# A change to a kernel

A Trainium2 kernel in raw Bass. Each change is traced through the code before it is run; then its result is given, and at the end why.

## The inputs

From the reference program:

~~~python
D_MODEL = 1024
BATCH = 1
SEQ = 512
DEPTH = 2
CHUNK = 64
N_META = 16
BLOCK_Q = 128
EPS = 1e-6
SB_HEADS = 8
SB_HEAD_DIM = D_MODEL // 16
SB_WIDTH = SB_HEADS * SB_HEAD_DIM
CONV_CH = D_MODEL // 2
CONV_K = 3
IN_COLS = 3 * SB_WIDTH + 3 * CONV_CH
POOL_WINDOWS = (2, 4, 8, 16)
POOL_CH = D_MODEL // len(POOL_WINDOWS)
PEER_HEADS = 8
PEER_NKEYS = 128
PEER_N = PEER_NKEYS * PEER_NKEYS
PEER_TOPK = 16
PEER_HALF = 128
PEER_TOKEN_BLOCK = 128
N_EVEN = (DEPTH + 1) // 2
N_ODD = DEPTH // 2
kernel_name = 'hybrid_stickbreak_conv_pool_peer_encoder'
_drawn_inputs = setup_inputs
def setup_inputs(seed: int = 0) -> dict:
    key = jax.random.key(seed)
    ks = jax.random.split(key, 16)
    f32 = jnp.float32
    nrm = lambda k, shape, scale: jax.random.normal(k, shape, f32) * scale
    gain = lambda k, shape: 1.0 + 0.02 * jax.random.normal(k, shape, f32)
    return {
        'x': nrm(ks[0], (BATCH, SEQ, D_MODEL), 1.0),
        'meta_tokens': nrm(ks[1], (N_META, D_MODEL), 1.0),
        'even_norm_g': gain(ks[2], (N_EVEN, D_MODEL)),
        'even_w_in': nrm(ks[3], (N_EVEN, D_MODEL, IN_COLS), D_MODEL ** -0.5),
        'even_q_norm_g': gain(ks[4], (N_EVEN, SB_HEAD_DIM)),
        'even_k_norm_g': gain(ks[5], (N_EVEN, SB_HEAD_DIM)),
        'even_conv_w': nrm(ks[6], (N_EVEN, CONV_K, CONV_CH), CONV_K ** -0.5),
        'even_w_out': nrm(ks[7], (N_EVEN, SB_WIDTH + CONV_CH, D_MODEL), (SB_WIDTH + CONV_CH) ** -0.5),
        'odd_norm_g': gain(ks[8], (N_ODD, D_MODEL)),
        'odd_pool_w': nrm(ks[9], (N_ODD, len(POOL_WINDOWS), POOL_CH, POOL_CH), POOL_CH ** -0.5),
        'odd_pool_scale': gain(ks[10], (N_ODD, D_MODEL)),
        'ffn_norm_g': gain(ks[11], (DEPTH, D_MODEL)),
        'peer_w_query': nrm(ks[12], (DEPTH, D_MODEL, PEER_HEADS * 2 * PEER_HALF), D_MODEL ** -0.5),
        'peer_sub_keys': nrm(ks[13], (DEPTH, 2, PEER_HEADS, PEER_NKEYS, PEER_HALF), PEER_HALF ** -0.5),
        'peer_u': nrm(ks[14], (DEPTH, PEER_N, D_MODEL), D_MODEL ** -0.5),
        'peer_v': nrm(ks[15], (DEPTH, PEER_N, D_MODEL), PEER_HEADS ** -0.5),
    }
def setup_inputs(seed=0):
    import zlib
    import numpy as np
    out = dict(_drawn_inputs(seed))
    spreads = {}
    factors = {'even_q_norm_g': 4.287,
     'even_k_norm_g': 3.897,
     'odd_norm_g': 10.816,
     'odd_pool_scale': 10.066,
     'ffn_norm_g': 2.998}
    for name, (base, spread) in spreads.items():
        noise = np.random.default_rng([zlib.crc32(name.encode()), seed]).standard_normal(out[name].shape)
        drawn = base * np.exp(spread * noise) if base else spread * noise
        out[name] = __import__('jax').numpy.asarray(drawn.astype(out[name].dtype))
    for name, factor in factors.items():
        out[name] = (out[name] * factor).astype(out[name].dtype)
    return out
~~~

## The kernel

This version passes the check below. Parts that the changes do not touch are left out, as marked.

~~~python
import itertools
import numpy as np
import concourse.bass as bass
from concourse import mybir
from contextlib import ExitStack
F32 = mybir.dt.float32
BF16 = mybir.dt.bfloat16
U32 = mybir.dt.uint32
ALU = mybir.AluOpType
ACT = mybir.ActivationFunctionType
AX = mybir.AxisListType
P = 128
D = 1024
KD = D // P
META = 16
SEQ = 512
XT = SEQ // P
TILES = XT + 1
HEADS = 8
DH = 64
# ... lines 21 to 24 left out
TOPK = 16
EXPERTS = NKEYS * NKEYS
CHUNK = 16
TILE_CHUNKS = P // CHUNK
PAIRS = TILE_CHUNKS // 2
TILE_ROWS = TILE_CHUNKS * CHUNK
# ... lines 31 to 36 stand in the diff
GELU_A = 2 * 0.7978845608028654
GELU_B = GELU_A * 0.044715
class Steps:
    def __init__(self, eng, sem, base=0):
        self.eng, self.sem, self.base, self.n = eng, sem, base, 0
    def did(self, ins):
        ins.then_inc(self.sem, 1)
        self.n += 1
    def settle(self):
        self.eng.wait_ge(self.sem, self.base + self.n)
def wait(eng, sem, value):
    if not (isinstance(value, int) and value <= 0):
        eng.wait_ge(sem, value)
def apart(eng):
    eng.nop(nofuse=True)
# ... lines 52 to 57 left out
class Place:
    def __init__(self, j, i):
        self.row = i if j is None else CHUNK + TILE_ROWS * j + i
        self.group = ORDER[self.row]
        before = [n for n in range(self.row) if ORDER[n] == self.group]
        self.uses = len(before)
        self.side = self.uses % 2
        self.dotted = before[-1] + 1 if self.uses > 0 else None
        self.summed = before[-2] + 1 if self.uses > 1 else None
# ... lines 67 to 74 left out
def program(nc, x, x_T, x_cat, meta_tokens, mixer_small, even_w_in, even_w_out, odd_norm_g, odd_pool_w, odd_pool_scale, ffn_norm_g, peer_w_query,
# ... lines 76 to 78 left out
    with ctx:
        def sem(name):
            return ctx.enter_context(nc.semaphore(name))
        def sb(name, shape, dt=F32, where=ctx):
            return where.enter_context(nc.sbuf_tensor(name, shape, dt))
        hres = sb("hres", [P, TILES, D])
        ident = sb("ident", [P, P])
        eps_col = sb("eps_col", [P, 1])
        ss = sb("ss", [P, TILES])
        rstd = sb("rstd", [P, TILES])
        nt_a = sb("newton_a", [P, 80])
        nt_b = sb("newton_b", [P, 80])
        psum = ctx.enter_context(nc.psum_tensor("psum", [P, 8, 512], F32))
# ... lines 92 to 126 left out
        idxT = sb("idxT", [P, 2 * P + META], U32)
        odd_g = sb("odd_g", [P, KD])
        pool_s = sb("pool_s", [P, D])
        pool_w = sb("pool_w", [P, 4, 2, 256])
# ... lines 131 to 137 stand in the diff
        hb = sb("hb", [P, D])
        hbT = sb("hbT", [P, KD, P])
        ffn_g = sb("ffn_g", [P, D])
        meta_hf = ring_early[0:META, 3, D:2 * D]
        meta_pf = prev[0:META, :]
# ... lines 143 to 159 left out
        soft = sb("soft", [P, P])
        soft_sum = sb("soft_sum", [P, HEADS])
        soft_r = sb("soft_r", [P, HEADS])
        gateT = sb("gateT", [P, 2 * P + META])
        idx_u = [sb(f"idx_u{i}", [P, CHUNK], U32) for i in range(2)]
        dot = [sb(f"dot{i}", [P, CHUNK]) for i in range(2)]
        weight = [sb(f"weight{i}", [P, CHUNK]) for i in range(2)]
        ga = sb("ga", [P, QUAD])
# ... lines 168 to 174 stand in the diff
        def pair_cells(at):
            return group(at.group)[:, D * at.side:D * at.side + 2 * D]
        def u_cell(at):
            return group(at.group)[:, D:2 * D]
        def v_cell(at):
# ... lines 180 to 186 stand in the diff
        s_x_T = [sem(f"x_T_loaded{q}") for q in range(4)]
# ... lines 188 to 230 left out
        s_proj = sem("out_projected")
# ... lines 232 to 239 left out
        s_hb = sem("hb_ready")
        s_hbT_ps = sem("hb_transposed")
        s_hbT = sem("hbT_copied")
        s_hd = sem("hb_kept_for_dots")
# ... lines 244 to 260 left out
        s_pstep = sem("first_tile_gate_step")
        s_idx = sem("tile_routed")
        s_pool = sem("pool_step")
        s_psq = sem("pool_squares_step")
        s_pguess = sem("pool_rstd_guessed")
        s_hf = sem("pool_input_ready")
        s_dT_ps = sem("pool_differences_ready")
        s_dT = sem("pool_differences_copied")
        s_prev = sem("previous_rows_kept")
        s_py = sem("pool_multiplied")
        s_padd = sem("pool_added")
        s_idx_u = sem("u_indices_staged")
        s_ring = [sem(f"rows_landed{i}") for i in range(RING)]
        s_meta_rows = sem("meta_rows_repeated")
        s_dot = sem("token_dotted")
# ... lines 276 to 278 left out
        s_gexp = sem("gelu_exponential_ready")
# ... lines 280 to 286 stand in the diff
        Z_HEAD = (1, 400, 16)
# ... lines 288 to 312 left out
        META_ROWS = hres[0:META, XT, :]
# ... lines 314 to 378 left out
        def mixer_constants(pool):
# ... lines 380 to 406 left out
            c.did(nc.gpsimd.affine_select(out=ident_b[:, :], in_=ident_b[:, :], compare_op=ALU.not_equal, fill=1.0,
                                          base=0, pattern=[[-1, P]], channel_multiplier=1))
            return c.n
        MIXER_CONSTANTS = 21
        def expert_constants(pool):
# ... lines 412 to 415 left out
            c = Steps(pool, s_setup)
# ... lines 417 to 422 stand in the diff
                                          compare_op=ALU.not_equal, fill=1.0, base=0,
                                          pattern=[[0, P // META], [-1, META]], channel_multiplier=1))
            for e in range(2):
                c.did(nc.gpsimd.affine_select(out=sel[:, e, :], in_=sel[:, e, :], compare_op=ALU.not_equal, fill=1.0,
                                              base=META * e, pattern=[[-1, P]], channel_multiplier=1))
            for i in range(P // META):
# ... lines 429 to 440 stand in the diff
            c.did(nc.gpsimd.memset(prev[:, :], 0.0))
# ... lines 442 to 612 left out
        PROJECTED = [XT] + list(range(XT))
# ... lines 614 to 848 left out
        def norm_scalar(act, job, n, src):
# ... lines 850 to 855 left out
            nc.scalar.activation(rstd[0:n, 0:1], ss[0:n, 0:1], ACT.Ln, scale=1.0 / D, bias=eps_col[0:n, :]).then_inc(s_hsq, 1)
            act.wait_ge(s_hsq, 2 * job + 2)
            nc.scalar.activation(rstd[0:n, 0:1], rstd[0:n, 0:1], ACT.Exp, scale=-0.5).then_inc(s_hguess, 1)
        def transposed_scalar(act, job, n):
            act.wait_ge(s_hbT_ps, job + 1)
            for half in range(2):
                nc.scalar.copy(hbT[:, 4 * half:4 * half + 4, 0:n],
                               (FA, FB)[half][:, 0:4 * n].rearrange("p (k n) -> p k n", k=4)).then_inc(s_hbT, 1)
        def norm_vector(dve, job, n, src, layer):
            dve.wait_ge(s_hguess, job + 1)
            newton(dve, Steps(dve, s_hnewton, (NEWTON + 1) * job), rstd[0:n, 0:1], ss[0:n, 0:1], D, rstd[0:n, 0:1], s_hnewton)
# ... lines 867 to 890 stand in the diff
            pe.wait_ge(s_wq, 16 * KD * (layer + 1))
            if isinstance(job, int) and job == 2:
                pe.wait_ge(s_read, first_piece(2))
            elif not isinstance(job, int) or job > 2:
                pe.wait_ge(s_routed, first_piece(job) + 1)
# ... lines 896 to 902 stand in the diff
            for k in range(k0, k1):
                ins = nc.tensor.matmul(dst[0:n, :], hbT[:, k, 0:n], wq[:, k, bass.ts(s, 512)],
                                       start=(k == 0), stop=(k == KD - 1))
            if k1 == KD:
                ins.then_inc(s_q_ps, 1)
        def query_scalar(act, piece, n, src):
            act.wait_ge(s_q_ps, piece + 1)
            nc.scalar.copy(q_sb[0:n, :], src[0:n, :]).then_inc(s_q, 1)
# ... lines 911 to 1050 left out
            def number():
                c.settle()
                nc.vector.scalar_tensor_tensor(out=top_i[r, bass.ts(s, 2 * TOPK)], in0=ia[r, :, :].rearrange("p a b -> p (a b)"),
                                               scalar=float(NKEYS), in1=ib[r, :, :].rearrange("p a b -> p (a b)"),
                                               op0=ALU.mult, op1=ALU.add).then_inc(s_routed, 1)
                dve.wait_ge(s_routed, piece + 2)
                assert c.n == TOPK_STEPS and e.n == 8, c.n
# ... lines 1058 to 1071 left out
        def piece_exponentials(act, s):
            act.wait_ge(s_plog, s + 1)
            c = slice(2 * TOPK * s, 2 * TOPK * s + 2 * TOPK)
            nc.scalar.activation(soft[:, c], soft[:, c], ACT.Exp).then_inc(s_pexp, 1)
# ... lines 1076 to 1088 left out
        def logits_vector(dve, job, n, heads=HEADS):
# ... lines 1090 to 1094 left out
        def gates_vector(dve, job, n, heads=HEADS):
# ... lines 1096 to 1103 left out
            nc.vector.tensor_tensor(s3, s3, soft_r[r, 0:heads].unsqueeze(2).to_broadcast([n, heads, TOPK]), ALU.mult).then_inc(s_gate, 1)
        def cols(u):
            return slice(2 * P, 2 * P + META) if isinstance(u, int) and u == 0 else bass.ds(CHUNK * ((u + 15) % 16), CHUNK)
# ... lines 1107 to 1124 stand in the diff
            nc.scalar.activation(squares[0:n, :], src, ACT.Square, accum_out=ss[0:n, 0:1]).then_inc(s_psq, 1)
            act.wait_ge(s_psq, 2 * k + 1)
            nc.scalar.activation(rstd[0:n, 0:1], ss[0:n, 0:1], ACT.Ln, scale=1.0 / D, bias=eps_col[0:n, :]).then_inc(s_psq, 1)
            act.wait_ge(s_psq, 2 * k + 2)
            nc.scalar.activation(rstd[0:n, 0:1], rstd[0:n, 0:1], ACT.Exp, scale=-0.5).then_inc(s_pguess, 1)
        def pool_norm_vector(dve, k, n, src, job=None):
            dve.wait_ge(s_oddw, ODD_LOADS)
            if not (isinstance(k, int) and k == 0):
                dve.wait_ge(s_prev_meta, 16)
            dve.wait_ge(s_pguess, k + 1)
            newton(dve, Steps(dve, s_pool, POOL_STEPS * k), rstd[0:n, 0:1], ss[0:n, 0:1], D, rstd[0:n, 0:1], s_pool)
            dve.wait_ge(s_pool, POOL_STEPS * (k + 1))
            if job is not None:
# ... lines 1138 to 1144 stand in the diff
            nc.vector.tensor_tensor(w, w, odd_g[:, :].unsqueeze(2).to_broadcast([P, KD, 256]), ALU.mult).then_inc(s_poolw, 1)
        s_poolw = sem("pool_weights_scaled")
        def meta_prev_sync(sp_):
            sp_.wait_ge(s_hf, 1)
            sp_.dma_start(prev[P - META:P, :], meta_pf).then_inc(s_prev_meta, 16)
        s_prev_meta = sem("meta_rows_placed")
        def pool_diff_tensor(pe, k, job, g):
            if g == 0:
                pe.wait_ge(s_hf, k + 1)
                pe.wait_ge(s_prev_meta, 16)
                pe.wait_ge(s_poolw, 1)
                pe.wait_ge(s_late, LATE_STEPS)
# ... lines 1157 to 1163 stand in the diff
        def pool_mix_tensor(pe, k, g):
            if g == 0:
                pe.wait_ge(s_dT, 2 * k)
            for c in range(2):
                last = nc.tensor.matmul((FA, FB)[g // 2][:, 256 * (g % 2):256 * (g % 2) + 256], hbT[:, 2 * g + c, :],
# ... lines 1169 to 1188 stand in the diff
        vu_rows = peer_vu.rearrange("l e d -> (l e) d")
        def number(j, c):
            return 0 if j is None else TILE_CHUNKS * j + 1 + c
        def gather_pool(pool, j, c, rows=range(CHUNK)):
# ... lines 1193 to 1207 stand in the diff
                                             ).then_inc(s_ring[at.group], 16)
        def at_token(hooks, i):
# ... lines 1210 to 1285 stand in the diff
                b, rows = batch(j, c, i)
                m, n = QUADS * u + b, len(rows)
                if i == rows[0]:
                    act.wait_ge(s_garg, m + 1)
# ... lines 1290 to 1304 stand in the diff
            return j == LAST and c == TILE_CHUNKS - 1
        def batch(j, c, i):
            sizes = [2] * 7 + [1, 1] if closing(j, c) else [QUAD] * QUADS
            ends = list(itertools.accumulate(sizes))
            b = next(n for n, end in enumerate(ends) if i < end)
            return b, range(ends[b] - sizes[b], ends[b])
        def gelu_argument(dve, m, par, cols):
            x, n = dot[par][:, cols[0]:cols[-1] + 1], len(cols)
            c = Steps(dve, s_gelu, (GELU1 + GELU2) * m)
            wait(dve, s_gexp, m)
# ... lines 1315 to 1320 left out
        def gelu_weights(dve, u, m, par, cols):
# ... lines 1322 to 1328 stand in the diff
            c.did(nc.vector.reciprocal(ge[:, 0:n], ge[:, 0:n]))
            c.settle()
# ... lines 1331 to 1342 stand in the diff
                at = Place(j, i if j is None else CHUNK * c + i)
# ... lines 1344 to 1349 stand in the diff
                if i == rows_now[0] and i > 0 and i < CHUNK - 1:
                    gelu_weights(dve, u, m - 1, par, batch(j, c, i - 1)[1])
                elif i == 0 and j is not None:
                    gelu_weights(dve, u - 1, m - 1, 1 - par, range(CHUNK - QUAD, CHUNK))
                if i == rows_now[-1]:
                    dve.wait_ge(s_dot, CHUNK * u + i + 1)
                    gelu_argument(dve, m, par, rows_now)
                if closing(j, c) and len(rows_now) == 1:
                    gelu_weights(dve, u, m, par, rows_now)
                at_token(hooks, i)
# ... lines 1360 to 1365 stand in the diff
            return [(at - CHUNK * c, f) for at, f in hooks if CHUNK * c <= at < CHUNK * c + CHUNK]
        TOOK, TURNED, TURN_TOOK, SCORE, SORT = 3, 4, 7, 8, 15
        QUERIED = (7, 27, 47, 67)
        def routing_tensor(pe, job, queried=QUERIED, first=0):
# ... lines 1370 to 1384 left out
        def routing_scalar(act, job, queried=QUERIED, first=0):
            hooks = []
            for n, at in enumerate(queried):
                p = first_piece(job) + first + n
                hooks += [(at + TOOK, lambda p=p: query_scalar(act, p, P, FA)),
                          (at + TURN_TOOK, lambda p=p: queryT_scalar(act, p, P))]
            return hooks
        def routing_vector(dve, job, queried=QUERIED, first=0, done=None):
# ... lines 1393 to 1403 left out
        def start_stages_tensor(pe, job, k, at=88):
# ... lines 1405 to 1409 left out
        def start_stages_scalar(act, job, k, src, at=88):
            def norm():
                if k is not None:
                    act.wait_ge(s_padd, k)
# ... lines 1414 to 1425 stand in the diff
        FIRST_START = 92
        block = ctx.enter_context(nc.Block())
        @block.sync
        def _(sp_):
# ... lines 1430 to 1436 left out
            wq_sync(sp_, 1, 0, KD)
# ... lines 1438 to 1450 stand in the diff
            assert n == MIXER_CONSTANTS
# ... lines 1452 to 1456 left out
            def tile(j):
                for c in range(TILE_CHUNKS):
                    gather_pool(pool, j, c)
                    if j == 1 and c < len(WINDOWS):
                        band_of_window(pool, c)
# ... lines 1462 to 1464 left out
        def _(act):
            mixer_scalar(act)
            act.wait_ge(s_mproj, 4)
            for c in range(4):
                nc.scalar.copy(META_ROWS[:, 256 * c:256 * c + 256], psum[32 * c:32 * c + META, 0, 0:256]).then_inc(s_mmix, 1)
# ... lines 1470 to 1481 stand in the diff
            first_query(0)
# ... lines 1483 to 1491 left out
            piece_exponentials(act, 0)
# ... lines 1493 to 1502 stand in the diff
                        def next_indices(c=c):
                            if c == TILE_CHUNKS - 1:
                                act.wait_ge(s_idx, j + 2)
# ... lines 1506 to 1524 stand in the diff
            iteration(1, start_stages_scalar(act, 4, None, tile_of(3)))
            iteration(2, start_stages_scalar(act, 5, 1, tile_of(0)))
            for j in range(3, LAST - 1):
# ... lines 1528 to 1534 stand in the diff
            dve.wait_ge(s_iota, 1)
# ... lines 1536 to 1548 left out
            for i, stage in enumerate(stages):
# ... lines 1550 to 1553 left out
                stage()
# ... lines 1555 to 1570 stand in the diff
                  (26, lambda: piece_gates(dve, 2)), (37, lambda: pool_norm_vector(dve, 0, META, META_ROWS)),
# ... lines 1572 to 1575 left out
            iteration(2, 0, start_stages_vector(dve, 5, 1, tile_of(0)))
# ... lines 1577 to 1583 stand in the diff
            mixer_tensor(pe)
            project_tensor(pe, 2)
# ... lines 1586 to 1609 left out
# ... lines 1610 to 1616 stand in the diff
                tile(j, routing_tensor(pe, j + 2) + list(start))
# ... lines 1618 to 1625 stand in the diff
# ... lines 1626 to 1656 left out
~~~

## The check

Each version is built for the chip and then run in the instruction-level simulator with its race detector on. The run must end, and the outputs must be finite and agree with the reference within bounds. A version can fail by a data race, a semaphore race, a deadlock, NaN or inf, wrong values, a read of memory that it has not written, or a refusal by the build. The simulator fills memory that was never written with NaN and refuses most reads of bytes that still belong to an earlier tile. The race detector takes semaphore waits and drains, with what follows from them, as order. Queue order serves between TensorE's matmuls and transposes, except in the row-tile case below; on another engine it does not order a compute instruction's write after an earlier compute instruction's read, whatever the distance. It also counts as data races, when nothing orders them, two engines on one PSUM bank and 32-partition quadrant, reads included; two matmuls from different row tiles of one tiling mode into one bank and quadrant; and two Pool instructions in which different Q7 cores both read or both write the same 16 partitions, the cores being counted from each operand's start partition. A wait on an engine's compute instruction covers its earlier compute instructions. Most reads of SBUF or PSUM bytes last written under another tensor's name are refused, padding included.

## Change 1, to the kernel above

~~~diff
--- before.py
+++ after.py
@@ -31,6 +31,12 @@
 QUAD = 4
 QUADS = CHUNK // QUAD
 W_SLOTS = 8
+BLOCK = 32
+BLOCKS = P // BLOCK
+RUN = CHUNK // 2
+RUNS = TILE_ROWS // RUN
+PARTS = 4
+PART = D // PARTS
 LISTS = 4
 WINDOWS = (2, 4, 8, 16)
 BIG = 1e30
@@ -131,7 +137,7 @@
         prev = sb("prev", [P, D])
         band = sb("band", [P, 4, P])
         band_prev = sb("band_prev", [P, 4, P])
-        w_col = sb("w_col", [P, W_SLOTS, P])
+        hb_b = sb("hb_b", [P, D])
         sb("unused", [P, P])
         ring_late = sb("ring_late", [P, GROUPS_LATE, 3 * D])
         ring_early = sb("ring_early", [P, GROUPS_EARLY, 3 * D])
@@ -168,7 +174,10 @@
         ge = sb("ge", [P, QUAD])
         gx = sb("gx", [P, QUAD])
         spread = sb("spread", [META, P])
-        fold = sb("fold", [P, P])
+        fold = sb("fold", [P, META])
+        block_fold = sb("block_fold", [P, BLOCK])
+        w_col = sb("w_col", [P, W_SLOTS, BLOCK])
+        gate_u = [sb(f"gate_u{i}", [P, CHUNK]) for i in range(2)]
         sel = sb("sel", [P, 2, P])
         def group(g):
             return ring_early[:, g, :] if g < GROUPS_EARLY else ring_late[:, g - GROUPS_EARLY, :]
@@ -180,7 +189,9 @@
             return group(at.group)[:, 2 * D * at.side:2 * D * at.side + D]
         meta_rows = psum[:, 0:2, :]
         hd = psum[:, 0:4, :].rearrange("p (h b) n -> p h (b n)", h=2)
-        y_ps = psum[:, 4:6, :]
+        y_ps = psum[:, 4:6, :].rearrange("p a (s n) -> p (a s) n", s=2)
+        def hb_of(job):
+            return hb[:, :] if job == 0 else (hb[:, :], hb_b[:, :], hres[:, XT, :])[(job - 1) % 3]
         FA, FB = psum[:, 6, :], psum[:, 7, :]
         QUERY_BANK, LATE_BANK = psum[:, 4, :], psum[:, 5, :]
         s_x = [sem(f"x_loaded{t}") for t in range(TILES)]
@@ -280,7 +291,9 @@
         s_weight = sem("expert_weights_ready")
         s_wcol = sem("weight_column_ready")
         s_acc = sem("slot_summed")
-        s_half = sem("first_half_of_tile_summed")
+        s_fill = sem("token_rows_repeated")
+        s_gtab = sem("gate_table_ready")
+        s_gate_u = sem("gates_staged")
         s_yadd = sem("tile_added")
         s_out = sem("output_stored")
         Z_AT = {3: (0, 0, 144), XT: (0, 144, 16), 2: (0, 160, 272), 1: (1, 0, 400), 0: (2, 0, 512)}
@@ -417,6 +430,7 @@
             c.did(nc.gpsimd.memset(spread[:, :], 0.0))
             c.did(nc.gpsimd.memset(fold[:, :], 0.0))
             c.did(nc.gpsimd.memset(sel[:, :, :], 0.0))
+            c.did(nc.gpsimd.memset(block_fold[:, :], 0.0))
             c.settle()
             c.did(nc.gpsimd.affine_select(out=spread[:, :].rearrange("p (g t) -> p g t", t=META),
                                           in_=spread[:, :].rearrange("p (g t) -> p g t", t=META),
@@ -429,12 +443,15 @@
                 c.settle()
                 c.did(nc.gpsimd.affine_select(out=fold[:, 0:META], in_=fold[:, 0:META], compare_op=ALU.not_equal, fill=1.0,
                                               base=-META * i, pattern=[[-1, META]], channel_multiplier=1))
+                if i < BLOCKS:
+                    c.did(nc.gpsimd.affine_select(out=block_fold[:, :], in_=block_fold[:, :], compare_op=ALU.not_equal,
+                                                  fill=1.0, base=-BLOCK * i, pattern=[[-1, BLOCK]], channel_multiplier=1))
             c.settle()
             for e in range(2):
                 unused = sel[:, e, :].rearrange("p (g t) -> p g t", t=META)[:, 1 - e::2, :]
                 c.did(nc.gpsimd.memset(unused, 0.0))
             assert c.n == SETUP_STEPS, c.n
-        SETUP_STEPS = 3 + 3 + P // META + 2
+        SETUP_STEPS = 4 + 3 + P // META + BLOCKS + 2
         def late_constants(pool):
             pool.wait_ge(s_proj, 2 * XT)
             c = Steps(pool, s_late)
@@ -867,24 +884,37 @@
             dve.wait_ge(s_hnewton, (NEWTON + 1) * (job + 1))
             dve.wait_ge(s_ffng, 16 * (layer + 1))
             hb_free(dve, job)
-            nc.vector.scalar_tensor_tensor(out=hb[0:n, :], in0=src, scalar=rstd[0:n, 0:1], in1=ffn_g[0:n, :],
+            nc.vector.scalar_tensor_tensor(out=hb_of(job)[0:n, :], in0=src, scalar=rstd[0:n, 0:1], in1=ffn_g[0:n, :],
                                            op0=ALU.mult, op1=ALU.mult).then_inc(s_hb, 1)
             dve.wait_ge(s_hb, job + 1)
         def hb_free(dve, job):
             wait(dve, s_hbT_ps, job)
-            wait(dve, s_hd, job)
+            if job == 1:
+                dve.wait_ge(s_hd, 1)
+            elif job == 2:
+                dve.wait_ge(s_proj, 2 * XT)
+            elif job == 3:
+                dve.wait_ge(s_psq, 1)
+                dve.wait_ge(s_hf, 1)
+            elif job > 3:
+                dve.wait_ge(s_fill, FILL_STEPS * RUNS * (job - 3))
             apart(dve)
-        def keep_scalar(act, job, dotted):
-            act.wait_ge(s_hb, job + 1)
-            if dotted is not None:
-                act.wait_ge(s_dot, dotted)
+        FILL_STEPS = 2 * BLOCKS
+        def keep_scalar(act):
+            act.wait_ge(s_hb, 1)
             apart(act)
-            if isinstance(job, int) and job == 0:
-                nc.scalar.copy(meta_hf, hb[0:META, :]).then_inc(s_hd, 1)
-                return
-            half = job % 2
-            dst = hd[:, bass.ds(half, 1), :].rearrange("p a d -> p (a d)")
-            nc.scalar.copy(dst, hb[:, :]).then_inc(s_hd, 1)
+            nc.scalar.copy(meta_hf, hb[0:META, :]).then_inc(s_hd, 1)
+        def fill_tensor(pe, f):
+            job, b = f // RUNS + 1, f % BLOCKS
+            pe.wait_ge(s_hb, job + 1)
+            if f:
+                pe.wait_ge(s_dot, CHUNK + RUN * (f - 1))
+            for half in range(2):
+                c = slice(512 * half, 512 * half + 512)
+                for g in range(BLOCKS):
+                    nc.tensor.matmul(rows_for((f + 1) % 2)[BLOCK * g:BLOCK * g + BLOCK, c],
+                                     ident[:, BLOCK * b:BLOCK * b + BLOCK], hb_of(job)[:, c],
+                                     start=True, stop=True).then_inc(s_fill, 1)
         def start_tensor(pe, job, n, layer):
             pe.wait_ge(s_hb, job + 1)
             pe.wait_ge(s_keys, 16 * (layer + 1))
@@ -896,7 +926,7 @@
             wait(pe, s_hbT, 2 * job)
             wait(pe, s_qT, first_piece(job))
             for k in range(KD):
-                last = nc.tensor.transpose((FA, FB)[k // 4][:, n * (k % 4):n * (k % 4) + n], hb[0:n, P * k:P * k + P],
+                last = nc.tensor.transpose((FA, FB)[k // 4][:, n * (k % 4):n * (k % 4) + n], hb_of(job)[0:n, P * k:P * k + P],
                                            ident[0:n, 0:n])
             last.then_inc(s_hbT_ps, 1)
         def query_tensor(pe, piece, s, n, k0, k1, dst):
@@ -1107,18 +1137,20 @@
         def tables_vector(dve, job, n, layer):
             dve.wait_ge(s_gate, counted(job))
             if not (isinstance(job, int) and job < 3):
-                dve.wait_ge(s_idx_u, TILE_CHUNKS * (job - 2) + 1)
+                dve.wait_ge(s_idx_u, staged(TILE_CHUNKS * (job - 2)))
+                dve.wait_ge(s_gate_u, STAGED * TILE_CHUNKS * (job - 2))
             col = P * ((job + 1) % 2)
-            nc.vector.tensor_copy(gateT[:, bass.ds(col, n)], soft[:, 0:n])
+            nc.vector.tensor_copy(gateT[:, bass.ds(col, n)], soft[:, 0:n]).then_inc(s_gtab, 1)
             nc.vector.tensor_scalar(idxT[:, bass.ds(col, n)], top_i[:, 0:n], float(EXPERTS * layer), None,
                                     ALU.add).then_inc(s_idx, 1)
         def tail_scalar(act, job, n, heads=HEADS):
             act.wait_ge(s_exp_in, counted(job))
             nc.scalar.activation(soft[0:n, 0:TOPK * heads], soft[0:n, 0:TOPK * heads], ACT.Exp).then_inc(s_exp, 1)
         def pool_norm_scalar(act, k, jobs, n, src):
-            act.wait_ge(s_yadd, 2 * k + 2)
             if k == 0:
-                act.wait_ge(s_mtaken, 2)
+                act.wait_ge(s_mtaken, PARTS)
+            else:
+                act.wait_ge(s_yadd, TAKEN * k)
             act.wait_ge(s_hb, jobs)
             act.wait_ge(s_qT_ps, first_piece(2) - 1 if isinstance(k, int) and k == 0 else first_piece(jobs) - 1)
             apart(act)
@@ -1138,7 +1170,7 @@
                 hb_free(dve, job)
             else:
                 dve.wait_ge(s_late, CLEARED)
-            nc.vector.tensor_scalar(meta_pf if job is None else hb[0:n, :], src, rstd[0:n, 0:1], None, ALU.mult).then_inc(s_hf, 1)
+            nc.vector.tensor_scalar(meta_pf if job is None else hb_of(job)[0:n, :], src, rstd[0:n, 0:1], None, ALU.mult).then_inc(s_hf, 1)
         def fold_gain_vector(dve):
             dve.wait_ge(s_oddw, ODD_LOADS)
             w = pool_w[:, :, :, :].rearrange("p g c n -> p (g c) n")
@@ -1157,7 +1189,7 @@
                 pe.wait_ge(s_routed, first_piece(job) + 1)
             for c in (2 * g, 2 * g + 1):
                 dst = (FA, FB)[c // 4][:, P * (c % 4):P * (c % 4) + P]
-                nc.tensor.matmul(dst, hb[:, P * c:P * c + P], band[:, c // 2, :], start=True, stop=False)
+                nc.tensor.matmul(dst, hb_of(job)[:, P * c:P * c + P], band[:, c // 2, :], start=True, stop=False)
                 last = nc.tensor.matmul(dst, prev[:, P * c:P * c + P], band_prev[:, c // 2, :], start=False, stop=True)
             if g == 3:
                 last.then_inc(s_dT_ps, 1)
@@ -1169,20 +1201,20 @@
                                         pool_w[:, g, c, :], start=(c == 0), stop=(c == 1))
             if g == 3:
                 last.then_inc(s_py, 1)
-        def pool_scalar(act, k):
+        def pool_scalar(act, k, job):
             act.wait_ge(s_dT_ps, k)
             for half in range(2):
                 nc.scalar.copy(hbT[:, 4 * half:4 * half + 4, :],
                                (FA, FB)[half].rearrange("p (k n) -> p k n", k=4)).then_inc(s_dT, 1)
-            nc.scalar.copy(prev[:, :], hb[:, :]).then_inc(s_prev, 1)
-        def pool_vector(dve, k, dst):
+            nc.scalar.copy(prev[:, :], hb_of(job)).then_inc(s_prev, 1)
+        def pool_vector(dve, k, dst, job):
             dve.wait_ge(s_py, k)
             dve.wait_ge(s_prev, k)
             for half in range(2):
                 c = slice(512 * half, 512 * half + 512)
-                nc.vector.tensor_tensor(hb[:, c], (FA, FB)[half], pool_s[:, c], ALU.mult).then_inc(s_pmul, 1)
+                nc.vector.tensor_tensor(hb_of(job)[:, c], (FA, FB)[half], pool_s[:, c], ALU.mult).then_inc(s_pmul, 1)
             dve.wait_ge(s_pmul, 2 * k)
-            nc.vector.tensor_tensor(dst, dst, hb[:, :], ALU.add).then_inc(s_padd, 1)
+            nc.vector.tensor_tensor(dst, dst, hb_of(job), ALU.add).then_inc(s_padd, 1)
             dve.wait_ge(s_padd, k)
         s_pmul = sem("pool_scaled")
         uv_rows = peer_uv.rearrange("l e d -> (l e) d")
@@ -1193,15 +1225,13 @@
             u = number(j, c)
             par = 0 if j is None else (1 + c) % 2
             if rows[0] == 0:
-                pool.wait_ge(s_idx_u, u + 1)
+                pool.wait_ge(s_idx_u, staged(u))
             for i in rows:
                 at = Place(j, i if j is None else CHUNK * c + i)
                 if at.dotted is not None:
                     pool.wait_ge(s_dot, at.dotted)
                 if at.summed is not None:
-                    pool.wait_ge(s_acc, at.summed)
-                    if at.summed <= CHUNK:
-                        pool.wait_ge(s_macc, 3 * at.summed)
+                    pool.wait_ge(s_acc, PARTS * at.summed)
                 apart(pool)
                 nc.gpsimd.indirect_dma_start(pair_cells(at), None, uv_rows if at.side else vu_rows,
                                              bass.IndirectOffsetOnAxis(idx_u[par][:, i:i + 1], 0)
@@ -1210,76 +1240,90 @@
             for at, step in hooks:
                 if at == i:
                     step()
-        META_PARTS = 4
+        TAKEN = BLOCKS * PARTS
+        STAGED = 2 * BLOCKS
+        def staged(u):
+            return 1 + STAGED * u
         def meta_part(n):
-            return y_ps[32 * n:32 * n + META, 0, 0:D // META_PARTS]
+            return y_ps[BLOCK * n:BLOCK * n + META, 0, :]
+        def block_part(b, n):
+            return y_ps[BLOCK * n:BLOCK * n + BLOCK, b, :]
         def part_cols(n):
-            return slice(D // META_PARTS * n, D // META_PARTS * (n + 1))
+            return slice(PART * n, PART * n + PART)
+        def block_rows(b):
+            return slice(BLOCK * b, BLOCK * b + BLOCK)
         def meta_sums_tensor(pe, hooks):
             for i in range(CHUNK):
                 at = Place(None, i)
                 pe.wait_ge(s_ring[at.group], 16 * (at.uses + 1))
                 pe.wait_ge(s_wcol, i + 1)
-                for n in range(META_PARTS):
-                    ins = nc.tensor.matmul(meta_part(n), w_col[:, i % W_SLOTS, 0:META], v_cell(at)[:, part_cols(n)],
-                                           start=False, stop=(i == CHUNK - 1), skip_group_check=True)
-                    ins.then_inc(s_macc if n < META_PARTS - 1 else s_acc, 1)
+                for n in range(PARTS):
+                    nc.tensor.matmul(meta_part(n), w_col[:, i % W_SLOTS, 0:META], v_cell(at)[:, part_cols(n)],
+                                     start=False, stop=(i == CHUNK - 1), skip_group_check=True).then_inc(s_acc, 1)
                 at_token(hooks, i)
-        s_macc = sem("meta_slot_parts_summed")
         s_mtaken = sem("meta_sum_parts_taken")
         def open_meta_sum(pe):
-            for n in range(META_PARTS):
+            for n in range(PARTS):
                 nc.tensor.matmul(meta_part(n), ident[0:META, 0:META], META_ROWS[:, part_cols(n)],
                                  start=True, stop=False, skip_group_check=True)
         def take_meta_sum(act):
-            act.wait_ge(s_acc, CHUNK)
-            act.wait_ge(s_macc, 3 * CHUNK)
-            for n in range(META_PARTS):
-                nc.scalar.copy(META_ROWS[:, part_cols(n)], meta_part(n)).then_inc(s_mtaken if n < 2 else s_yadd, 1)
+            act.wait_ge(s_acc, PARTS * CHUNK)
+            for n in range(PARTS):
+                nc.scalar.copy(META_ROWS[:, part_cols(n)], meta_part(n)).then_inc(s_mtaken, 1)
+        def open_block(pe, j, b):
+            if j == 0:
+                pe.wait_ge(s_mtaken, PARTS)
+            else:
+                pe.wait_ge(s_yadd, TAKEN * (j - 1) + PARTS * (b + 1))
+            for n in range(PARTS):
+                nc.tensor.matmul(block_part(b, n), ident[:, block_rows(b)], tile_of(j % XT)[:, part_cols(n)],
+                                 start=True, stop=False, skip_group_check=True)
         def sums_tensor(pe, j, c, hooks=()):
-            u = number(j, c)
-            final = closing(j, c)
-            ends = c == TILE_CHUNKS - 1
-            tail = 1 if final else QUAD
-            def add_row(i, halves, stop=False):
-                at = Place(j, CHUNK * c + i)
+            for i in range(CHUNK):
+                row = CHUNK * c + i
+                b = row // RUN % BLOCKS
+                if row < RUN * BLOCKS and row % RUN == 0:
+                    open_block(pe, j, b)
+                at = Place(j, row)
                 pe.wait_ge(s_ring[at.group], 16 * (at.uses + 1))
-                pe.wait_ge(s_wcol, CHUNK * u + i + 1)
-                for half in halves:
-                    ins = nc.tensor.matmul(y_ps[:, half, :], w_col[:, i % W_SLOTS, :],
-                                           v_cell(at)[:, 512 * half:512 * half + 512],
-                                           start=False, stop=stop, skip_group_check=True)
-                return ins
-            for i in range(CHUNK - tail if ends else CHUNK):
-                add_row(i, (0, 1)).then_inc(s_acc, 1)
+                pe.wait_ge(s_wcol, CHUNK * number(j, c) + i + 1)
+                last = row >= TILE_ROWS - RUN * BLOCKS and row % RUN == RUN - 1
+                for n in range(PARTS):
+                    nc.tensor.matmul(block_part(b, n), w_col[:, i % W_SLOTS, :], v_cell(at)[:, part_cols(n)],
+                                     start=False, stop=last, skip_group_check=True).then_inc(s_acc, 1)
                 at_token(hooks, i)
-            if ends:
-                for i in range(CHUNK - tail, CHUNK):
-                    ins = add_row(i, (0,), i == CHUNK - 1)
-                ins.then_inc(s_half, 1)
-                for i in range(CHUNK - tail, CHUNK):
-                    add_row(i, (1,), i == CHUNK - 1).then_inc(s_acc, 1)
-                    at_token(hooks, i)
-        def open_sum(pe, j):
-            if j == 0:
-                pe.wait_ge(s_mtaken, 2)
-                pe.wait_ge(s_yadd, 2)
+        def take_block(act, j, b):
+            act.wait_ge(s_acc, PARTS * (CHUNK + TILE_ROWS * (j + 1) - RUN * (BLOCKS - 1 - b)))
+            for n in range(PARTS):
+                nc.scalar.copy(hres[block_rows(b), j % XT, part_cols(n)], block_part(b, n)).then_inc(s_yadd, 1)
+        def staged_cells(u, table, staging):
+            c = (u - 1) % TILE_CHUNKS
+            col = P * ((u - 1) // TILE_CHUNKS % 2) + 2 * TOPK * (c // 2)
             for half in range(2):
-                pe.wait_ge(s_yadd, 2 * j + 1 + half)
-                nc.tensor.matmul(y_ps[:, half, :], ident[:, :], tile_of(j % XT)[:, 512 * half:512 * half + 512],
-                                 start=True, stop=False, skip_group_check=True)
-        def take_scalar(act, j):
-            for half in range(2):
-                if half == 0:
-                    act.wait_ge(s_half, j + 1)
-                else:
-                    act.wait_ge(s_acc, CHUNK + TILE_ROWS * (j + 1))
-                nc.scalar.copy(tile_of(j % XT)[:, 512 * half:512 * half + 512], y_ps[:, half, :]).then_inc(s_yadd, 1)
+                b = 2 * (c % 2) + half
+                for g in range(BLOCKS):
+                    yield (staging[BLOCK * g:BLOCK * g + BLOCK, RUN * half:RUN * half + RUN],
+                           table[block_rows(b), col + RUN * g:col + RUN * g + RUN])
         def stage_u(act, u, par):
             wait(act, s_dot, CHUNK * (u - 1))
             apart(act)
-            nc.scalar.copy(idx_u[par][:, :], idxT[:, cols(u)]).then_inc(s_idx_u, 1)
-        def columns_scalar(act, j, c, base, hooks=()):
+            if u == 0:
+                nc.scalar.copy(idx_u[par][:, :], idxT[:, cols(u)]).then_inc(s_idx_u, 1)
+                return
+            for cell, entry in staged_cells(u, idxT, idx_u[par]):
+                nc.scalar.copy(cell, entry).then_inc(s_idx_u, 1)
+        def stage_gates(act, u, par):
+            j, c = (u - 1) // TILE_CHUNKS, (u - 1) % TILE_CHUNKS
+            if j == 0:
+                act.wait_ge(s_pstep, 3 * (c // 2 + 1))
+            else:
+                act.wait_ge(s_gtab, j)
+            if u > 2:
+                act.wait_ge(s_gmul, QUADS * (u - 1))
+            for cell, entry in staged_cells(u, gateT, gate_u[par]):
+                nc.scalar.copy(cell, entry).then_inc(s_gate_u, 1)
+        s_gmul = sem("gated_dots_ready")
+        def columns_scalar(act, j, c, hooks=()):
             u = number(j, c)
             par = 0 if j is None else (1 + c) % 2
             for i in range(CHUNK):
@@ -1290,15 +1334,9 @@
                     wait(act, s_weight, m)
                     nc.scalar.activation(ge[:, 0:n], ga[:, 0:n], ACT.Exp, scale=-GELU_B).then_inc(s_gexp, 1)
                     act.wait_ge(s_weight, m + 1)
-                if j is not None:
-                    act.wait_ge(s_acc, CHUNK * u + i + 1 - W_SLOTS)
-                    if CHUNK * u + i < CHUNK + W_SLOTS:
-                        act.wait_ge(s_macc, 3 * (CHUNK * u + i + 1 - W_SLOTS))
-                elif i >= W_SLOTS:
-                    act.wait_ge(s_acc, i + 1 - W_SLOTS)
-                    act.wait_ge(s_macc, 3 * (i + 1 - W_SLOTS))
-                cols = META if j is None else P
-                nc.scalar.activation(w_col[:, i % W_SLOTS, 0:cols], base[:, 0:cols], ACT.Copy,
+                wait(act, s_acc, PARTS * (CHUNK * u + i + 1 - W_SLOTS))
+                base = fold if j is None else block_fold
+                nc.scalar.activation(w_col[:, i % W_SLOTS, 0:base.shape[-1]], base[:, :], ACT.Copy,
                                      scale=weight[par][:, i:i + 1]).then_inc(s_wcol, 1)
                 at_token(hooks, i)
         def closing(j, c):
@@ -1322,7 +1360,9 @@
             x, n = slice(cols[0], cols[-1] + 1), len(cols)
             c = Steps(dve, s_gelu, (GELU1 + GELU2) * m + GELU1)
             wait(dve, s_weight, m)
-            nc.vector.tensor_tensor(gx[:, 0:n], dot[par][:, x], gate_cols(u, cols), ALU.mult).then_inc(s_gmul, 1)
+            if u:
+                dve.wait_ge(s_gate_u, STAGED * u)
+            nc.vector.tensor_tensor(gx[:, 0:n], dot[par][:, x], gate_cols(u, par, cols), ALU.mult).then_inc(s_gmul, 1)
             dve.wait_ge(s_gexp, m + 1)
             c.did(nc.vector.tensor_scalar(ge[:, 0:n], ge[:, 0:n], 1.0, None, ALU.add))
             c.settle()
@@ -1331,12 +1371,11 @@
             dve.wait_ge(s_gmul, m + 1)
             wait(dve, s_wcol, CHUNK * (u - 2) + cols[-1] + 1)
             nc.vector.tensor_tensor(weight[par][:, x], gx[:, 0:n], ge[:, 0:n], ALU.mult).then_inc(s_weight, 1)
-        s_gmul = sem("gated_dots_ready")
-        def gate_cols(u, cols):
-            if isinstance(u, int) and u == 0:
+        def gate_cols(u, par, cols):
+            if u == 0:
                 return gateT[:, 2 * P + cols[0]:2 * P + cols[-1] + 1]
-            return gateT[:, bass.ds(CHUNK * ((u + 15) % 16) + cols[0], len(cols))]
-        def dots_vector(dve, j, c, rows, hooks=()):
+            return gate_u[par][:, cols[0]:cols[-1] + 1]
+        def dots_vector(dve, j, c, hooks=()):
             u = number(j, c)
             par = 0 if j is None else (1 + c) % 2
             for i in range(CHUNK):
@@ -1344,6 +1383,13 @@
                 b, rows_now = batch(j, c, i)
                 m = QUADS * u + b
                 dve.wait_ge(s_ring[at.group], 16 * (at.uses + 1))
+                if j is None:
+                    rows = meta_rows.rearrange("p a b -> p (a b)")
+                else:
+                    f = (TILE_ROWS * j + CHUNK * c + i) // RUN
+                    rows = rows_for((f + 1) % 2)
+                    if i % RUN == 0:
+                        dve.wait_ge(s_fill, FILL_STEPS * (f + 1))
                 cell = u_cell(at)
                 nc.vector.scalar_tensor_tensor(out=cell, in0=cell, scalar=1.0, in1=rows,
                                                op0=ALU.mult, op1=ALU.mult, accum_out=dot[par][:, i:i + 1]).then_inc(s_dot, 1)
@@ -1360,6 +1406,7 @@
         def tile_of(slot, n=P):
             return hres[0:n, bass.ds(slot, 1), :].rearrange("p a d -> p (a d)")
         LAST = 2 * XT - 1
+        FILL_AHEAD = 12
         def rows_for(half):
             return hd[:, bass.ds(half, 1), :].rearrange("p a d -> p (a d)")
         def of_chunk(hooks, c):
@@ -1414,12 +1461,12 @@
                 norm_scalar(act, job, P, src)
             if k is None:
                 return [(at, norm), (at + 14, lambda: transposed_scalar(act, job, P))]
-            return [(at, lambda: pool_norm_scalar(act, k, job, P, src)), (at + 11, lambda: pool_scalar(act, k)),
+            return [(at, lambda: pool_norm_scalar(act, k, job, P, src)), (at + 11, lambda: pool_scalar(act, k, job)),
                     (at + 22, norm), (at + 30, lambda: transposed_scalar(act, job, P))]
         def start_stages_vector(dve, job, k, src, at=88):
             if k is None:
                 return [(at + 16, lambda: norm_vector(dve, job, P, src, 0))]
-            return [(at + 8, lambda: pool_norm_vector(dve, k, P, src, job)), (at + 23, lambda: pool_vector(dve, k, src)),
+            return [(at + 8, lambda: pool_norm_vector(dve, k, P, src, job)), (at + 23, lambda: pool_vector(dve, k, src, job)),
                     (at + 30, lambda: norm_vector(dve, job, P, src, 1))]
         META_QUERIED = (7, 23)
         FIRST_QUERIED = (31, 47, 63, 79)
@@ -1438,13 +1485,13 @@
             keys_sync(sp_, 1)
             gain_sync(sp_, 1)
             for t in range(XT - 1):
-                sp_.wait_ge(s_yadd, 2 * (XT + 2 + t))
+                sp_.wait_ge(s_yadd, TAKEN * (XT + t + 1))
                 sp_.dma_start(out[0, P * t:P * t + P, :], hres[:, t, :]).then_inc(s_out, 16)
-            for half in range(2):
-                c = slice(512 * half, 512 * half + 512)
-                sp_.wait_ge(s_yadd, 2 * (XT + 1 + XT) - 1 + half)
-                sp_.dma_start(out[0, P * (XT - 1):P * XT, c], hres[:, XT - 1, c]).then_inc(s_out, 16)
-            sp_.wait_ge(s_out, 16 * (XT + 1))
+            for b in range(BLOCKS):
+                sp_.wait_ge(s_yadd, TAKEN * LAST + PARTS * (b + 1))
+                rows = slice(P * (XT - 1) + BLOCK * b, P * (XT - 1) + BLOCK * b + BLOCK)
+                sp_.dma_start(out[0, rows, :], hres[block_rows(b), XT - 1, :]).then_inc(s_out, 16)
+            sp_.wait_ge(s_out, 16 * (XT - 1 + BLOCKS))
         @block.gpsimd
         def _(pool):
             n = mixer_constants(pool)
@@ -1470,12 +1517,11 @@
             act.wait_ge(s_mmix, 4)
             norm_scalar(act, 0, META, META_ROWS)
             transposed_scalar(act, 0, META)
-            keep_scalar(act, 0, None)
+            keep_scalar(act)
             act.wait_ge(s_mix, 2)
             norm_scalar(act, 1, P, tile_of(0))
             meta_scalar(act)
             transposed_scalar(act, 1, P)
-            keep_scalar(act, 1, None)
             def first_query(s):
                 query_scalar(act, first_piece(1) + s, P, QUERY_BANK)
                 queryT_scalar(act, first_piece(1) + s, P)
@@ -1493,10 +1539,12 @@
             for i in range(7, 2 * TILES):
                 take_projected(act, i)
             def tile(j, hooks, more=True):
-                if j:
-                    take_scalar(act, j - 1)
+                if j == 0:
+                    take_meta_sum(act)
                 else:
-                    take_meta_sum(act)
+                    hooks = list(hooks) + [(4, lambda: take_block(act, j - 1, BLOCKS - 1))]
+                hooks = list(hooks) + [(TILE_ROWS - RUN * (BLOCKS - 1 - b) + 4, lambda b=b: take_block(act, j, b))
+                                       for b in range(BLOCKS - 1)]
                 for c in range(TILE_CHUNKS):
                     stage = []
                     if more or c < TILE_CHUNKS - 1:
@@ -1506,19 +1554,18 @@
                             if isinstance(j, int) and j == 0 and c % 2 and c < TILE_CHUNKS - 1:
                                 act.wait_ge(s_piece, (c + 1) // 2 + 1)
                             stage_u(act, number(j, c) + 1, c % 2)
-                        stage = [(0, next_indices)]
-                    columns_scalar(act, j, c, ident, stage + of_chunk(hooks, c))
-            def kept(j):
-                return [(1, lambda: keep_scalar(act, j + 2, CHUNK + TILE_ROWS * j))]
+                        stage = [(0, next_indices),
+                                 (8, lambda c=c: stage_gates(act, number(j, c) + 1, c % 2))]
+                    columns_scalar(act, j, c, stage + of_chunk(hooks, c))
             def iteration(j, start=()):
-                tile(j, kept(j) + routing_scalar(act, j + 2) + [(94, lambda: tail_scalar(act, j + 2, P))] + list(start))
+                tile(j, routing_scalar(act, j + 2) + [(94, lambda: tail_scalar(act, j + 2, P))] + list(start))
             act.wait_ge(s_setup, SETUP_STEPS)
             early = routing_scalar(act, 1, META_QUERIED, 2)
-            columns_scalar(act, None, 0, fold, of_chunk(early, 0) + [(12, lambda: piece_exponentials(act, 1))])
+            columns_scalar(act, None, 0, of_chunk(early, 0) + [(12, lambda: piece_exponentials(act, 1)), (12, lambda: stage_gates(act, 1, 1))])
             tile(0, [(at - CHUNK, f) for at, f in early if at >= CHUNK] +
                  [(15, lambda: norm_scalar(act, 2, P, tile_of(1))),
                   (19, lambda: piece_exponentials(act, 2)), (20, lambda: pool_norm_scalar(act, 0, 3, META, META_ROWS)),
-                  (22, lambda: transposed_scalar(act, 2, P)), (23, lambda: keep_scalar(act, 2, CHUNK)),
+                  (22, lambda: transposed_scalar(act, 2, P)),
                   (33, lambda: piece_exponentials(act, 3))] +
                  routing_scalar(act, 2, FIRST_QUERIED) + [(104, lambda: tail_scalar(act, 2, P))] +
                  start_stages_scalar(act, 3, None, tile_of(2), FIRST_START))
@@ -1528,7 +1575,7 @@
                 iteration(j, start_stages_scalar(act, j + 3, j - 1, tile_of(j - 2)))
             iteration(LAST - 1)
             tile(LAST, (), more=False)
-            take_scalar(act, LAST)
+            take_block(act, LAST, BLOCKS - 1)
         @block.vector
         def _(dve):
             mixer_vector(dve)
@@ -1555,16 +1602,14 @@
             piece_indices(dve, 0)
             def tile(j, hooks):
                 for c in range(TILE_CHUNKS):
-                    dots_vector(dve, j, c, rows_for((j + 1) % 2), of_chunk(hooks, c))
+                    dots_vector(dve, j, c, of_chunk(hooks, c))
             def iteration(j, layer, start=()):
-                dve.wait_ge(s_hd, j + 2)
                 tile(j, routing_vector(dve, j + 2) + tables_hooks(dve, j + 2, layer, 96) + list(start))
             dve.wait_ge(s_meta_rows, 1)
             stages = topk_stages(dve, first_piece(1) + 1, 1, P)
-            dots_vector(dve, None, 0, meta_rows.rearrange("p a b -> p (a b)"),
+            dots_vector(dve, None, 0,
                         [(1 + i, stages[i]) for i in range(TOPK_STAGES)] +
                         [(14, lambda: piece_indices(dve, 1)), (15, lambda: piece_gates(dve, 0))])
-            dve.wait_ge(s_hd, 2)
             early = routing_vector(dve, 1, META_QUERIED, 2, piece_indices)
             tile(0, [(at - CHUNK, f) for at, f in early] +
                  [(4, lambda: piece_gates(dve, 1)), (21, lambda: norm_vector(dve, 2, P, tile_of(1), 0)),
@@ -1577,7 +1622,6 @@
             for j in range(3, LAST - 1):
                 iteration(j, 1, start_stages_vector(dve, j + 3, j - 1, tile_of(j - 2)))
             iteration(LAST - 1, 1)
-            dve.wait_ge(s_hd, LAST + 2)
             tile(LAST, ())
         @block.tensor
         def _(pe):
@@ -1610,7 +1654,8 @@
             for i in range(7, 2 * TILES):
                 project_tensor(pe, i)
             def tile(j, hooks):
-                open_sum(pe, j)
+                hooks = list(hooks) + [(RUN * g - FILL_AHEAD, lambda g=g: fill_tensor(pe, RUNS * j + g))
+                                       for g in range(2, RUNS + 2 if j < LAST else RUNS)]
                 for c in range(TILE_CHUNKS):
                     sums_tensor(pe, j, c, of_chunk(hooks, c))
             def iteration(j, start=()):
@@ -1618,8 +1663,9 @@
             pe.wait_ge(s_setup, SETUP_STEPS)
             pe.wait_ge(s_mix, 2 * XT)
             open_meta_sum(pe)
+            fill_tensor(pe, 0)
             early = routing_tensor(pe, 1, META_QUERIED, 2)
-            meta_sums_tensor(pe, of_chunk(early, 0))
+            meta_sums_tensor(pe, of_chunk(early, 0) + [(CHUNK + RUN - FILL_AHEAD, lambda: fill_tensor(pe, 1))])
             tile(0, [(at - CHUNK, f) for at, f in early if at >= CHUNK] + [(18, lambda: start_tensor(pe, 2, P, 0))] +
                  routing_tensor(pe, 2, FIRST_QUERIED) + start_stages_tensor(pe, 3, None, FIRST_START))
             iteration(1, start_stages_tensor(pe, 4, None))
~~~

### Trace

1. Hunks in diff order.
   - New constants: BLOCK=32, BLOCKS=4, RUN=8, RUNS=16, PARTS=4, PART=256.
   - `hb_b` takes the old place of `w_col`. `w_col` shrinks to [P,8,32] and moves, `fold` shrinks to [P,16], and `block_fold` and `gate_u` are new.
   - `y_ps` becomes psum[:,4:6] seen as [P,4,256]. `hb_of` rotates over `hb`, `hb_b` and hres slot XT.
   - Semaphores: `s_half` and `s_macc` go; `s_fill`, `s_gtab` and `s_gate_u` come.
   - Setup gains one memset and four selects.
   - `hb_free`, `keep_scalar`, the new `fill_tensor`, the transposes and the pool stages use `hb_of`.
   - `tables_vector`, `pool_norm_scalar` and the gather waits change counts.
   - The sums go per 32-token block, with `open_block` and `take_block`. Indices and gates are staged block-wise.
   - Dots wait on `s_fill`; output is stored per block; the engine bodies lose the `s_hd` waits and gain the hooks.

2. Setup count. Memsets: spread, fold, sel, block_fold make 4. Selects: 1 for spread and 2 for sel make 3. The loop adds 8 for fold and 4 for block_fold, and 2 final memsets follow. `SETUP_STEPS = 4 + 3 + P // META + BLOCKS + 2` is 21, which agrees. The block_fold memset precedes `c.settle()`, and each loop turn settles before its select.

3. Token layout. Does row r of a tile pair gathered rows with the right tokens? Run f has b=f%4. In `staged_cells`, for chunk c, b=2*(c%2)+half and the slots start at 32*(c//2)+8g, so partitions 32g..32g+31 hold block b with slot 32q+8g+r. Four values of q, four g and eight r give 128 slots per block. `fill_tensor` with ident columns 32b..32b+31 puts those tokens on each group g. `w_col` is block_fold times weight, so the sum over p folds the four groups onto 32 tokens. The table column P*(j%2) equals `P * ((job + 1) % 2)` for job=j+1. The layout is consistent.

4. Fills. f=0 writes banks 2-3, f=1 banks 0-1. Fill f waits `s_dot >= 16+8*(f-1)`: f=1 waits for all 16 meta dots, f=2 for tile 0 rows 0-7, which are the readers of the same half. Dots of run f wait `FILL_STEPS * (f + 1)`, and 8 increments are made per fill. The four matmuls use the full row range with different column tiles, which the Trainium skill allows in one bank. What used banks 2-3 before f=0 is in left-out lines.

5. `hb_of` reuse. Job 4 takes job 1's `hb` and waits s_fill 8*16=128, exactly fills 0-15. Job 3 takes hres slot XT after `s_psq >= 1` and `s_hf >= 1`, the last readers of META_ROWS. Job 2's `hb_b` waits `s_proj` 8, the same threshold as the late constants; which earlier buffers lie there is left out. Transposes are covered by `s_hbT_ps >= job`. Nothing fails on the printed lines.

6. Blocks in PSUM. `block_part(b, n)` is `y_ps[32n:32n+32, b, :]`. Block 0 is bank 4 columns 0-255, block 1 is bank 4 columns 256-511, and blocks 2 and 3 are the halves of bank 5. All four quadrants are used by every block. So blocks 0 and 1 share bank × quadrant for every n.

   Question: does `take_block` ever read a bank that the PE is writing? In tile 0, ACT's hook for b=0 is at 128-24+4=108. It waits `s_acc >= 4*(16+128-24)=480`, which covers meta plus rows 0..103, the end of run 12. Run 13, rows 104-111, belongs to b=13%4=1, again bank 4. The PE's row 104 waits its ring and `s_wcol` 16+104+1=121. ACT posted that on its own queue before reaching hook 108, since the hook follows the `w_col` write of row 108.

   Thus rows 104-108 may be multiplied into bank 4 while ACT copies block 0 out of bank 4 in the same quadrants.

7. Does another wait order them? ACT's row 108 waits `s_acc` for row 100 only. The exponential before row 108 waits on weights, hence on dots and gathers, and these need ring cells whose summed rows are earlier. The dots themselves wait on fills, and `fill_tensor` for g=15 hooks after PE row 108 (8*15-12=108). That fill serves the dots of rows 120 on, which ACT's row 108 does not need. On the PE side, no wait on `s_yadd` stands before row 105: `open_block` runs only for rows below 32. Neither direction is ordered, so the pair is a conflict: ACT reading and TensorE writing one bank and quadrant. The disjoint columns do not help; the Trainium skill's PSUM page says disjoint columns of one bank still collide.

8. The same fault recurs for blocks 2 and 3. `take_block(j, 2)` at hook 124 reads bank 5 while run 15 writes block 3 there. At a tile change, `open_block(1, 0)` waits only `s_yadd` 4 (TAKEN*0+4), so it may write bank 4 while block 1 of tile 0 is still being copied.

9. A second fault concerns the accumulation bits. `open_block` uses `start=True` for each block. Row 0 opens block 0 in bank 4, and rows 0-7 add to it. Row 8 opens block 1 with `start=True`, and the Trainium skill states that this clears the written bits of the whole 2 KiB bank in each quadrant touched. Block 0's bits are then clear. Its next matmul, row 32, has `start=False` and overwrites, dropping the residual and rows 0-7. Blocks 2 and 3 go the same way at row 24. `skip_group_check=True` does not restore the bits. The values would be wrong even without a race, but finite.

10. Remaining places. `s_yadd` per tile is 4*4=16=TAKEN; the output waits 16*(5+t) for tiles 4 to 6 and 16*7+4(b+1) for the last, which match. `stage_gates` waits `s_gmul` 4*(u-1), the last use of that parity. `s_out` totals 3+4=7 transfers. ACT's take of block 3 at hook 4 of the next tile comes before PE row 24 needs it, so no cycle appears. SBUF growth is under 1 KiB per partition.

11. Weighing. Two faults stand: the unordered ACT read against PE writes in banks 4 and 5, present on every tile, and the cleared bits that spoil sums. The race is flagged during the run by the detector; the wrong values would show only in the comparison at the end. The forecast is a data race on a PSUM bank, first around row 104 of tile 0, with wrong values behind it.

Verdict before the run: it fails with a data race (chance of passing: 3 in 100).

### Result

The version failed with a data race.

~~~text
PsumBankConflict: PSUM bank conflict (core 0): Activation READ(psum) and the earlier PE WRITE(psum) both use PSUM bank 4, partitions 0-31, and nothing orders them: the earlier instruction is PE instruction #1650 and engine Activation is only synchronized with PE instructions through #1637.
Prior Instruction I-23933 :  PE Matmult wait:S[weight_column_ready]>=124 out=[dt.float32@psum_set+2304:[[4096, 32], [1, 256]]] in=[dt.float32@ring_late_set+5120:[[6144, 128], [1, 256]], dt.float32@w_col_set+96:[[256, 128], [1, 32]]] start_tensor_calc=False stop_tensor_calc=False tile_size=(128, 32) tile_position=(0, 0)  update:S[slot_summed]++1
Current Instruction I-7513 : ACT TensorCopy wait:S[slot_summed]>=480 out=[dt.float32@hres_set:[[5120, 32], [1, 256]]] in=[dt.float32@psum_set+2048:[[4096, 32], [1, 256]]]  update:S[tile_added]++1
~~~

## Trying a fix

Steps 6 to 9 found this. ACT's read at `psum_set+2048`, after `slot_summed` >= 480, is block 0; PE's write at +2304, with `weight_column_ready` >= 124, is row 107 of block 1, also in bank 4. Repair by bank pair keeps the four column tiles; step 9's cleared bits need mending too.

~~~diff
--- before.py
+++ after.py
@@ -1275,8 +1275,8 @@
                 pe.wait_ge(s_mtaken, PARTS)
             else:
-                pe.wait_ge(s_yadd, TAKEN * (j - 1) + PARTS * (b + 1))
+                pe.wait_ge(s_yadd, TAKEN * (j - 1) + PARTS * ((b | 1) + 1))
             for n in range(PARTS):
                 nc.tensor.matmul(block_part(b, n), ident[:, block_rows(b)], tile_of(j % XT)[:, part_cols(n)],
-                                 start=True, stop=False, skip_group_check=True)
+                                 start=(b % 2 == 0), stop=False, skip_group_check=True)
         def sums_tensor(pe, j, c, hooks=()):
             for i in range(CHUNK):
@@ -1294,5 +1294,5 @@
                 at_token(hooks, i)
         def take_block(act, j, b):
-            act.wait_ge(s_acc, PARTS * (CHUNK + TILE_ROWS * (j + 1) - RUN * (BLOCKS - 1 - b)))
+            act.wait_ge(s_acc, PARTS * (CHUNK + TILE_ROWS * (j + 1) - RUN * (BLOCKS - 1 - (b | 1))))
             for n in range(PARTS):
                 nc.scalar.copy(hres[block_rows(b), j % XT, part_cols(n)], block_part(b, n)).then_inc(s_yadd, 1)
@@ -1543,7 +1543,7 @@
                     take_meta_sum(act)
                 else:
-                    hooks = list(hooks) + [(4, lambda: take_block(act, j - 1, BLOCKS - 1))]
-                hooks = list(hooks) + [(TILE_ROWS - RUN * (BLOCKS - 1 - b) + 4, lambda b=b: take_block(act, j, b))
-                                       for b in range(BLOCKS - 1)]
+                    hooks = list(hooks) + [(4, lambda b=b: take_block(act, j - 1, b)) for b in range(BLOCKS - 2, BLOCKS)]
+                hooks = list(hooks) + [(TILE_ROWS - 2 * RUN + 4, lambda b=b: take_block(act, j, b))
+                                       for b in range(BLOCKS - 2)]
                 for c in range(TILE_CHUNKS):
                     stage = []
@@ -1576,5 +1576,6 @@
             iteration(LAST - 1)
             tile(LAST, (), more=False)
-            take_block(act, LAST, BLOCKS - 1)
+            for b in range(BLOCKS - 2, BLOCKS):
+                take_block(act, LAST, b)
         @block.vector
         def _(dve):
~~~

Blocks 0 and 1 are taken after row 111, blocks 2 and 3 after row 127, and each bank reopens only after both takes. Only the even block clears bits; the odd block's opening overwrites clear columns. `s_yadd` still gains 16 per tile. PE row 16 now needs ACT's hook 4, which comes earlier, so no cycle appears. Later tiles, with the rotation of `hb_of` and left-out lines, have not yet run and remain the main risk. Chance of passing: 72 in 100.

The patched version passed the check.

The pass confirms that both faults are gone, in the simulator only: the patched version was not run on a chip. It cures them and keeps the four column tiles. It gives up copying block 0 during run 13 and block 2 during run 15. No run tested a hunk alone; the higher `s_yadd` threshold adds nothing that `s_wcol` does not already order. The printed lines show no other place to mend.

## Why change 1 failed

The rule, from the check and the Trainium skill's PSUM page: conflicts go by bank and 32-partition quadrant, not by address. By that page, on the chip a TensorE write overlapping a ScalarE read there raises `PSUM_COLLISION` and mostly corrupts the read, so harm follows (not run).

Before the change each half of `y_ps` was one bank. `s_half` let ACT copy the first only when all its rows were summed, and `open_sum` opened each bank once per tile.

The trace in hindsight. Steps 6 and 7 decided it, with the right hook, threshold and bank.

Step 8 is partly false: "it may write bank 4 while block 1 of tile 0 is still being copied". Block 1 is copied at hook 116. PE's row 127 waits `s_wcol` 16 + 128 = 144, posted later on ACT, which covers those copies before `open_block(1, 0)`. Its claim about block 2 holds by the code: hook 124 against rows 120-124 in bank 5; the message does not name that pair.

Step 9's second fault agrees with the PSUM page, though no run showed its wrong values. The patched version removes it with `start=(b % 2 == 0)`.

Step 1 is false in one detail: by the diff, `hb_free` only waits and `keep_scalar` still reads `hb`, so neither uses `hb_of`. Its "output is stored per block" holds for the last tile only; step 10 has the waits right. Nothing in the fault rests on either.

Step 4 left earlier users of banks 2-3 open, and step 5 the buffers under `hb_b`. The patched version's pass settles these for the checker only.

To carry over. When an accumulator is split into column blocks that share a PSUM bank and quadrants, check that each read-out of one block is ordered by waits against every matmul into its neighbour in the bank, and that opening one block does not clear the written bits of another that still has rows to add.
